# A change to a kernel

A Trainium2 kernel in raw Bass. Each change is traced through the code before it is run; then its result is given, and at the end why.

## The inputs

From the reference program:

~~~python
D_MODEL = 1024
BATCH = 1
SEQ = 256
DEPTH = 2
CONV_CH = D_MODEL // 2
CONV_WIDTH = 31
DIFF_QK_DIM = 64
DIFF_V_DIM = 2 * DIFF_QK_DIM
DIFF_HEADS = D_MODEL // 256
MOBA_HEAD_DIM = 64
MOBA_HEADS = D_MODEL // 128
MOBA_BLOCK = 256
MOBA_TOPK = 3
MOBA_Q_CHUNK = 32
ATTN_Q_BLOCK = 128
D_FF = 4 * D_MODEL
ROPE_THETA = 10000.0
N_BRANCHES = 3
LN_EPS = 1e-5
NEG = -1e30
DEEPNORM_ALPHA = (2.0 * DEPTH) ** 0.25
DEEPNORM_BETA = (8.0 * DEPTH) ** -0.25
COLS_CONV = 2 * CONV_CH
COLS_DIFF_QK = 2 * DIFF_HEADS * DIFF_QK_DIM
COLS_DIFF_V = DIFF_HEADS * DIFF_V_DIM
COLS_MOBA = MOBA_HEADS * MOBA_HEAD_DIM
COLS_GATE = N_BRANCHES * D_MODEL
IN_COLS = COLS_CONV + 2 * COLS_DIFF_QK + COLS_DIFF_V + 3 * COLS_MOBA + COLS_GATE
DEPTH_2 = 1
N_HEADS = 8
HEAD_DIM = 64
ATTN_WIDTH = N_HEADS * HEAD_DIM
KV_RANK = 128
IDX_HEADS = 8
IDX_DIM = 64
TOPK_MAX = 256
Q_BLOCK = 128
CHUNK = 128
GMLP_GROUPS = 4
GMLP_GROUP_DIM = 128
GMLP_WIDTH = GMLP_GROUPS * GMLP_GROUP_DIM
NUM_BUCKETS = 32
def setup_inputs(seed=0):
    out = dict(first_inputs(seed))
    for name, value in second_inputs(seed + 1).items():
        if name != "x":
            out[name + "_2"] = value
    return out
def setup_inputs(seed=0):
    import zlib
    import numpy as np
    out = dict(_drawn_inputs(seed))
    spreads = {}
    factors = {'b_gate': 5.037,
     'conv_b': 4.14,
     'conv_ln_g': 10.295,
     'conv_ln_b': 4.185,
     'lam_q1': 5.681,
     'lam_k1': 2.8,
     'lam_q2': 3.899,
     'lam_k2': 5.542,
     'diff_subln_g': 4.717,
     'b_ff1': 3.237,
     'kv_norm_g_2': 64.0,
     'ln_v_g_2': 162.52,
     'ln_v_b_2': 63.808,
     'b_spatial_2': 143.972,
     'norm1_g_2': 3.248,
     'norm2_g_2': 16.386,
     'router_group_b_2': 20.917,
     'router_expert_b_2': 50.815,
     'final_norm_g_2': 200.0,
     'rel_bias_2': 5.256}
    for name, (base, spread) in spreads.items():
        noise = np.random.default_rng([zlib.crc32(name.encode()), seed]).standard_normal(out[name].shape)
        drawn = base * np.exp(spread * noise) if base else spread * noise
        out[name] = __import__('jax').numpy.asarray(drawn.astype(out[name].dtype))
    for name, factor in factors.items():
        out[name] = (out[name] * factor).astype(out[name].dtype)
    return out
~~~

## The kernel

This version passes the check below. Parts that the changes do not touch are left out, as marked.

~~~python
import math
from contextlib import ExitStack
import numpy as np
import concourse.bass as bass
from concourse import mybir
F32, F32R, I32 = mybir.dt.float32, mybir.dt.float32r, mybir.dt.int32
ALU, ACT, AX = mybir.AluOpType, mybir.ActivationFunctionType, mybir.AxisListType
P = 128
T = 256
TT = T // P
D = 1024
KC = D // P
BANK = 512
NEG = -1e30
LAYERS = 2
CONV_CH, CONV_W = 512, 31
CC = CONV_CH // P
PAD = CONV_W - 1
# ... lines 19 to 21 left out
LN_EPS = 1e-5
HD = 64
TASKS = 16
# ... lines 25 to 35 stand in the diff
C_CB, C_CG, C_CBT, C_GB, C_F1 = 0, 4, 8, 12, 36
C_CW = 68
C_ALL = C_CW + CONV_W * CC
def unit_cols(u):
    return 12 * P if U_BR <= u < U_WO else UCOLS
N_HEADS, KV_RANK, TOPK, EPS = 8, 128, 64, 1e-6
# ... lines 42 to 56 left out
def raw_inc(u):
    return 48 if U_BR <= u % UNITS < U_WO else 16
def raw_count(u):
# ... lines 60 to 66 stand in the diff
    shape[axis] = n
    return a.broadcast_to(shape)
def build(nc, t, out):
    ctx = ExitStack()
    with ctx:
        def sb(name, shape, dt=F32):
            return ctx.enter_context(nc.sbuf_tensor(name, shape, dt))
        def sem(name):
            return ctx.enter_context(nc.semaphore(name))
        raw = sb("raw", [P, RAW, UCOLS])
        with ExitStack() as dense:
            w_hi = dense.enter_context(nc.sbuf_tensor("w_hi", [P, SPLIT, UCOLS], F32R))
            w_lo = dense.enter_context(nc.sbuf_tensor("w_lo", [P, SPLIT, UCOLS], F32R))
# ... lines 80 to 82 left out
        br_hi = sb("br_hi", [P, 3, CC, T], F32R)
        br_lo = sb("br_lo", [P, 3, CC, T], F32R)
# ... lines 85 to 89 left out
        cv = sb("cv", [P, CC, T])
        hpad = sb("hpad", [P, CC, PAD + T])
        rope = sb("rope", [P, 3, 512])
        E = sb("E", [P, 2, 2, T])
        pT = sb("pT", [P, 512])
        o_nat = sb("o_nat", [P, TT, 4, P])
        qkT = sb("qkT", [P, 4, 4, T])
        vv = sb("vv", [P, 2, TT, 512])
# ... lines 98 to 100 left out
        ident = sb("ident", [P, P])
        ones = sb("ones", [P, P])
        alpha = sb("alpha", [P, 1])
        mask = sb("mask", [P, P])
        rot = sb("rot", [P, 4, TT, HD])
        prm_all = sb("prm_all", [P, LAYERS, C_ALL])
        prm = sb("prm", [P, C_ALL])
        gsub = sb("gsub", [P, LAYERS, P])
        linit = sb("linit", [P, 2, LAYERS])
        lamv = sb("lamv", [P, 4, LAYERS * HD])
        lams = sb("lams", [P, 2, LAYERS])
        nlam = sb("nlam", [P, LAYERS])
        row_cw = E[0:CONV_W * CC].rearrange("p s i t -> p (s i t)")[:, 0:LAYERS * P].rearrange("p (l c) -> p l c", l=LAYERS)
# ... lines 114 to 125 stand in the diff
        ACC, PT_B, O_B, TB, UB = 0, 2, 3, 4, 5
        hn = gT[:, 16:24, :].rearrange("p (a c) t -> p a (c t)", a=TT)
# ... lines 128 to 208 left out
        summed, shifted = sem("summed"), sem("shifted")
        dve_link2 = sem("dve_link2")
        raw_in = [sem(f"raw_in{s}") for s in range(RAW)]
        hi_done, split_done, unit_done = sem("hi_done"), sem("split_done"), sem("unit_done")
        evac_a, evac_d = sem("evac_a"), sem("evac_d")
        const_in, bcast_in, x_in, lnb1_in, lnb2_in = sem("const_in"), sem("bcast_in"), sem("x_in"), sem("lnb1_in"), sem("lnb2_in")
        setup_p, setup_mm, setup_c, lam_sum, lam_exp = sem("setup_p"), sem("setup_mm"), sem("setup_c"), sem("lam_sum"), sem("lam_exp")
        PRM_ROWS, T5_ROW = 1, 2
        xT_done, xT_hid, xT_lod = sem("xT_done"), sem("xT_hid"), sem("xT_lod")
        x_scaled, tile_done, x_out = sem("x_scaled"), sem("tile_done"), sem("x_out")
        rotated, roped, qk_T, qk_copied = sem("rotated"), sem("roped"), sem("qk_T"), sem("qk_copied")
# ... lines 220 to 233 stand in the diff
        def rows(ap, k):
            return ap.rearrange("l (k p) n -> p (l k) n", p=P), k
        w_in, w_in_k = rows(t["w_in"], KC)
        w_br = [rows(t[n], CC)[0] for n in ("w_conv_out", "w_diff_out", "w_moba_out")]
        w_o, w_o_k = rows(t["w_o"], KC)
        w_f1, w_f1_k = rows(t["w_ff1"], KC)
        w_f2, w_f2_k = rows(t["w_ff2"], D_FF // P)
        def unit3(ring, slot, k, n):
# ... lines 242 to 247 stand in the diff
        def moe_counts(r, i):
            def plus(count, per_round, per_turn):
# ... lines 250 to 314 left out
        def latent_dve(dve, kind, s):
            a, p = s // 4, s % 4
            if kind == "output":
                dve.wait_ge(a2_hi, s + 1)
                nc.vector.tensor_tensor(br_lo[:, 0, p, a * P:(a + 1) * P], ps[:, TB, 0:P], br_hi[:, 0, p, a * P:(a + 1) * P].bitcast(F32), ALU.subtract).then_inc(a2_lo, 1)
        @block.sync
        def _(sp):
            sp.dma_start(x_nat[:], t["x"].rearrange("o (a p) d -> p (o a) d", p=P)).then_inc(x_in, 16)
            def load(base, u, dst, src):
                sp.wait_ge(split_done, base + u + 1)
                sp.dma_start(dst, src).then_inc(raw_in[u % RAW], 16)
            with sp.Fori(0, LAYERS) as l:
                base = l * UNITS
# ... lines 328 to 334 stand in the diff
                        for i, name in enumerate(("ln1_g", "ln1_b", "b_ff2")):
                            sp.dma_start(lnb[:, i, :], t[name][bass.ds(l, 1), :].rearrange("o d -> (o d)").partition_broadcast(P)).then_inc(lnb1_in, 16)
                for c in range(KC):
                    u = U_BR + c
                    sp.wait_ge(split_done, base + u + 1)
                    for b in range(3):
                        sp.dma_start(unit3(raw, u % RAW, 12, P)[:, b * CC:(b + 1) * CC, :],
                                     w_br[b][:, bass.ds(l * CC, CC), c * P:(c + 1) * P]).then_inc(raw_in[u % RAW], 16)
# ... lines 343 to 426 left out
        def _(pool):
            links = [0]
            def link(ins, base=0):
                links[0] += 1
                ins.then_inc(pool_link, 1)
                pool.wait_ge(pool_link, base + links[0])
# ... lines 433 to 440 left out
            alphas = bc(alpha[:], 1, TT).broadcast_to([P, TT, D])
            with pool.Fori(0, LAYERS) as l:
                links[0] = 0
                base = l * POOL_LINKS
# ... lines 445 to 458 stand in the diff
                        pool.wait_ge(xT_done, l * 8 + 8)
                        link(nc.gpsimd.tensor_tensor(x_nat[:], x_nat[:], alphas, ALU.mult), base)
                        nc.gpsimd.tensor_tensor(x_nat[:], x_nat[:], bc(lnb[:, 2, :], 1, TT), ALU.add).then_inc(x_scaled, 1)
            assert links[0] == POOL_LINKS
# ... lines 463 to 501 left out
        def _(act):
            links = [0]
            def link(ins, base=0):
                links[0] += 1
                ins.then_inc(act_link, 1)
                act.wait_ge(act_link, base + links[0])
# ... lines 508 to 536 left out
            with act.Fori(0, LAYERS) as l:
                links[0] = 0
                base, lbase = l * UNITS, l * ACT_LINKS
# ... lines 540 to 545 left out
                def make_xT(k):
                    for b in range(4):
                        act.wait_ge(xT_done, l * 8 + k * 4 + b + 1)
                        nc.scalar.activation(xT_hi[:, 2 * b:2 * b + 2, :], ps[:, ACC + b, :].rearrange("p (c t) -> p c t", c=2), ACT.Copy).then_inc(xT_hid, 1)
                act.wait_ge(x_out, l * 2 * TT + 1)
                nc.scalar.activation(prm[:], prm_all[:, bass.ds(l, 1), :].rearrange("p o c -> p (o c)"), ACT.Copy).then_inc(prm_cur, 1)
                make_xT(0)
                act.wait_ge(prm_cur, l + 1)
                for u in range(U_BR):
# ... lines 555 to 566 stand in the diff
                    elif u >= U_GATE:
                        for c in range(2):
# ... lines 569 to 626 stand in the diff
                    nc.scalar.activation(xT_hi[:, c, :], mix[:, c % 2, 0, :], ACT.Copy, scale=0.5).then_inc(m_hi, 1)
                for k in range(3):
# ... lines 629 to 805 left out
        def _(dve):
            links = [0]
            def link(ins, base=0):
# ... lines 809 to 820 stand in the diff
                nc.vector.tensor_tensor(w_lo[:, u % SPLIT, 0:n], raw[:, u % RAW, 0:n], w_hi[:, u % SPLIT, 0:n].bitcast(F32), ALU.subtract).then_inc(split_done, 1)
            dve.sem_inc(split_done, RAW_CREDIT)
            split(0, 0)
# ... lines 824 to 828 left out
            nc.vector.tensor_reduce(lams[:], pairs[:, 0].rearrange("p a (l d) -> p a l d", l=LAYERS), AX.X, ALU.add).then_inc(lam_sum, 1)
# ... lines 830 to 832 left out
            link(nc.vector.tensor_tensor(nlam[:], lams[:, 1, :], lams[:, 0, :], ALU.subtract))
            link(nc.vector.tensor_tensor(nlam[:], nlam[:], linit[:, 0, :], ALU.subtract))
            first_links = links[0]
# ... lines 836 to 844 stand in the diff
                        nc.vector.tensor_tensor(xT_lo[:, 2 * b:2 * b + 2, :], ps[:, ACC + b, :].rearrange("p (c t) -> p c t", c=2),
                                                xT_hi[:, 2 * b:2 * b + 2, :].bitcast(F32), ALU.subtract).then_inc(xT_lod, 1)
                def layer_norm(k, u):
                    dve.wait_ge(x_scaled, l * 2 + k + 1)
                    for a in range(TT):
# ... lines 850 to 853 left out
                        for h in range(2):
                            cols = slice(h * BANK, (h + 1) * BANK)
# ... lines 856 to 870 left out
                    for a in range(TT):
                        link(nc.vector.scalar_tensor_tensor(out=x_nat[:, a, :], in0=x_nat[:, a, :], scalar=mv[:, a, 0:1], in1=lnb[:, 0, :], op0=ALU.subtract, op1=ALU.mult), lbase)
                        nc.vector.scalar_tensor_tensor(out=x_nat[:, a, :], in0=x_nat[:, a, :], scalar=nw[:, 1, a:a + 1], in1=lnb[:, 1, :], op0=ALU.mult, op1=ALU.add).then_inc(x_out, 1)
                make_xT(0)
# ... lines 875 to 904 stand in the diff
                        q = 0 if n // 2 in (0, 2) else 2
                        x = ps[:, UB + u % 3, :].rearrange("p (a h d) -> p a h d", a=TT, d=HD)
                        r1 = rope[:, n % 2, :].rearrange("p (a h d) -> p a h d", a=TT, d=HD)
                        r2 = rope[:, 2, :].rearrange("p (a h d) -> p a h d", a=TT, d=HD)
                        dve.wait_ge(unit_done, base + u + 1 + SPLIT_CREDIT)
                        if n >= 2:
                            dve.wait_ge(qk_T, l * 8 + n - 1)
# ... lines 912 to 966 stand in the diff
                for c in range(KC):
                    u = U_BR + c
# ... lines 969 to 1013 left out
            def then(ins):
                n2[0] += 1
                ins.then_inc(dve_link2, 1)
                dve.wait_ge(dve_link2, n2[0])
# ... lines 1018 to 1042 left out
            def add_product(u):
                for a in range(TT):
# ... lines 1045 to 1048 left out
                    for h in range(2):
                        cols = slice(h * BANK, (h + 1) * BANK)
                        last = nc.vector.tensor_tensor(x_nat[:, a, cols], x_nat[:, a, cols], ps[:, ACC + 2 * a + h, :], ALU.add)
                    last.then_inc(x_out, 1)
            def top_keys(a, part):
                nk = P * (a + 1)
                x, work, tmp, m8 = idx[:, a, 0:nk], cv[:, 2, 0:nk], cv[:, 3, 0:nk], nw[:, 0, :]
                diag = x[:, nk - P:nk]
# ... lines 1057 to 1060 left out
                if part < 2:
                    for r in range(TOPK // 16 - 1):
                        then(nc.vector.max(m8, work))
                        then(nc.vector.match_replace(work, m8, work, -3.0e38))
                    return
# ... lines 1066 to 1077 stand in the diff
            rms_rows(0, hn, lnb[:, 0, :])
            make_xT2(0)
            split2(G2 + 1)
            def probabilities(s):
# ... lines 1082 to 1085 left out
                nc.vector.tensor_tensor(e, e, bc(rs2[:, s % 4, :], 2, nk), ALU.mult).then_inc(s2_prob, 1)
# ... lines 1087 to 1254 left out
            def moe_round(r):
# ... lines 1256 to 1291 left out
                for h in range(2):
                    dve.wait_ge(scattered[h], plus(PAIRS, PAIRS, 2))
                    for a in range(TT):
                        cols = slice(h * BANK, (h + 1) * BANK)
# ... lines 1296 to 1305 left out
        def _(pe):
# ... lines 1307 to 1312 left out
            def transposed(u, bank, xT, ready=None, between=None):
                w = weights(u, KC, 256)
                for c in range(2):
                    if between is not None and c == 1:
                        between()
                    for k in range(KC):
                        if ready is not None and c == 0 and k % 2 == 0:
                            pe.wait_ge(xT_lod, ready + (k // 2 + 1))
                        cols = slice(c * P, (c + 1) * P)
# ... lines 1322 to 1353 left out
            with pe.Fori(0, LAYERS) as l:
                base = l * UNITS
                def ready(u):
                    pe.wait_ge(split_done, base + u + 1 + RAW_CREDIT)
                def make_xT(k):
                    for a in range(TT):
# ... lines 1360 to 1363 left out
                        for c in range(KC):
                            last = nc.tensor.transpose(ps[:, ACC + c // 2, (c % 2) * T + a * P:(c % 2) * T + (a + 1) * P], x_nat[:, a, c * P:(c + 1) * P], ident[:])
                            if a == TT - 1 and c % 2 == 1:
# ... lines 1367 to 1379 stand in the diff
                    if s >= 1:
                        pe.wait_ge(probT_copied, l * TASKS + s)
                    for i in range(1 if s < 8 else 2):
                        for b in range(s % 2 + 1):
                            last = nc.tensor.transpose(ps[:, PT_B, (2 * i + b) * P:(2 * i + b + 1) * P], E[:, s % 2, i, b * P:(b + 1) * P], ident[:])
                    last.then_inc(probT_done, 1)
                def values(s):
# ... lines 1387 to 1404 stand in the diff
                    ready(u)
                    if u >= 3:
                        v = u - 3
                        if v in U_QK:
                            pe.wait_ge(rotated, l * 8 + U_QK.index(v) + 1)
                        else:
                            pe.wait_ge(evac_a, l * EV_A + evac_before(v + 1)[0])
                    if u in U_QK or u in U_V:
# ... lines 1413 to 1418 stand in the diff
                        if n >= 1:
                            pe.wait_ge(qk_copied, l * 8 + n)
                        for c in range(2):
# ... lines 1422 to 1454 stand in the diff
                    u = U_BR + c
                    ready(u)
                    w = weights(u, 12, P)
# ... lines 1458 to 1469 stand in the diff
                    last.then_inc(unit_done, 1)
                for k in range(4):
# ... lines 1472 to 1475 left out
                def ff2(j, u, i=0, jj=None, start=False, stop=False):
                    pe.wait_ge(split_done, base + i * 4 + (u + 1 + RAW_CREDIT))
# ... lines 1478 to 1504 left out
            def small(w, half):
                n = 2 * (w - X_IX) + half
                if 0 <= n < 8:
# ... lines 1508 to 1513 left out
                    for i in range(2):
                        part = slice(i * HD, (i + 1) * HD)
# ... lines 1516 to 1518 left out
                if 0 <= n < 4:
# ... lines 1520 to 1523 left out
                    for i in range(2):
                        part = slice(i * HD, (i + 1) * HD)
# ... lines 1526 to 1713 left out
    scale = np.float32(HD ** -0.5)
# ... lines 1715 to 1738 left out
~~~

## The check

Each version is built for the chip and then run in the instruction-level simulator with its race detector on. The run must end, and the outputs must be finite and agree with the reference within bounds. A version can fail by a data race, a semaphore race, a deadlock, NaN or inf, wrong values, a read of memory that it has not written, or a refusal by the build. The simulator fills memory that was never written with NaN and refuses most reads of bytes that still belong to an earlier tile.

## Change 1, to the kernel above

~~~diff
--- before.py
+++ after.py
@@ -25,11 +25,12 @@
 U_QK = (4, 5, 6, 7, 10, 11, 12, 13)
 U_V = (8, 9, 14, 15)
 U_GATE = 16
+COLS_OF = (0, 2, 1, 3) + tuple(range(4, 28))
+CONV_TAPS = {2: 8, 3: 8, 4: 4, 5: 4, 6: 4, 7: 4, 8: 9, 9: 9, 10: 5, 11: 5, 12: 5, 13: 5, 14: 8, 15: 8, 16: 8, 17: 8, 18: 8, 19: 8, 20: 6}
 U_BR = 28
 U_WO = U_BR + KC
 U_FF = U_WO + 4
 UNITS = U_FF + 2 * FFJ
-U_POOL = (4, 10, 16, 18, 20)
 RAW, SPLIT = 4, 2
 RAW_CREDIT, SPLIT_CREDIT = RAW, SPLIT
 UCOLS = 2048
@@ -60,7 +61,7 @@
     return sum(raw_inc(v) for v in range(u % RAW, u + 1, RAW))
 RAW_INCS = [raw_count(UNITS - RAW + s) for s in range(RAW)]
 CONSTS, BCASTS = 11 * 16, 6 * 16
-POOL_LINKS, ACT_LINKS, DVE_LINKS = 1, 1, 115
+POOL_LINKS, ACT_LINKS, DVE_LINKS = 1, 1, 99
 def bc(ap, axis, n):
     a = ap.unsqueeze(axis)
     shape = list(a.shape)
@@ -114,12 +115,11 @@
         row_v = pT[0:C_CW, 0:LAYERS * P].rearrange("p (l c) -> p l c", l=LAYERS)
         nm = sb("nm", [P, 2, 2])
         rs = sb("rs", [P, 2, 2])
-        rr = sb("rr", [P, 2])
+        rr = sb("rr", [P, 4, 2])
         ss = sb("ss", [P, TT * 4])
         st = sb("st", [P, TT, 2, 6])
         mv = sb("mv", [P, TT, 2])
         nmr = sb("nmr", [P, TT])
-        counted = sb("counted", [1, 1])
         nw = sb("nw", [P, 3, 8])
         junk = lamv[:, 0, :]
         ps = ctx.enter_context(nc.psum_tensor("ps", [P, 8, BANK], F32))
@@ -220,14 +220,14 @@
         prm_cur, conv_link = sem("prm_cur"), sem("conv_link")
         csum_done, c_dev, c_sq, c_norm, c_tanh, c_silu, c_hi, c_lo = [sem(x) for x in (
             "csum_done", "c_dev", "c_sq", "c_norm", "c_tanh", "c_silu", "c_hi", "c_lo")]
-        score_done, neg_max, exp_done, prob_done = sem("score_done"), sem("neg_max"), sem("exp_done"), sem("prob_done")
+        score_done, neg_max, exp_done, prob_done, inv_done = sem("score_done"), sem("neg_max"), sem("exp_done"), sem("prob_done"), sem("inv_done")
         probT_done, probT_copied, pv_done, pv_copied, moba_lo = [sem(x) for x in (
             "probT_done", "probT_copied", "pv_done", "pv_copied", "moba_lo")]
         o_normed, oT_done, oT_hid, oT_lod = sem("o_normed"), sem("oT_done"), sem("oT_hid"), sem("oT_lod")
         mixed, m_hi, m_lo = sem("mixed"), sem("m_hi"), sem("m_lo")
         ff_sq, ff_hi, ff_lo = sem("ff_sq"), sem("ff_hi"), sem("ff_lo")
         dve_link, act_link, pool_link = sem("dve_link"), sem("act_link"), sem("pool_link")
-        stored, pool_lo = sem("stored"), sem("pool_lo")
+        stored = sem("stored")
         block = ctx.enter_context(nc.Block())
         def split_counts(g):
             return LAYERS * RAW_INCS[g % RAW] + sum(16 * LOADS.get(v - G2, 1) for v in range(G2 + (g - G2) % RAW, g + 1, RAW))
@@ -242,6 +242,10 @@
             return ring[:, slot, 0:k * n].rearrange("p (k n) -> p k n", k=k)
         def evac_before(u):
             return len([v for v in range(u) if v not in U_QK]), len([v for v in range(u) if v in U_QK])
+        def score(s):
+            return ps[:, 0:2, (s % 2) * T:(s % 2 + 1) * T]
+        def value(s):
+            return ps[:, O_B, (s % 2) * P:(s % 2 + 1) * P]
         EV_A = U_BR - len(U_QK) + FFJ
         EV_D = len(U_QK) + KC
         EV_A_IN = U_BR - len(U_QK)
@@ -328,7 +332,7 @@
                 for u in range(U_BR):
                     if u == 2:
                         sp.wait_ge(const_in, CONSTS)
-                    load(base, u, unit3(raw, u % RAW, KC, 256), w_in[:, bass.ds(l * KC, KC), u * 256:(u + 1) * 256])
+                    load(base, u, unit3(raw, u % RAW, KC, 256), w_in[:, bass.ds(l * KC, KC), COLS_OF[u] * 256:(COLS_OF[u] + 1) * 256])
                     if u == 12:
                         sp.wait_ge(x_out, l * 2 * TT + 1)
                         sp.wait_ge(z_stored, 16)
@@ -445,14 +449,6 @@
                 pool.wait_ge(xT_done, l * 8 + 4)
                 pool.wait_ge(x_in, 16)
                 nc.gpsimd.tensor_tensor(x_nat[:], x_nat[:], alphas, ALU.mult).then_inc(x_scaled, 1)
-                for u in range(U_BR):
-                    if u in U_QK:
-                        n = U_QK.index(u)
-                        pool.wait_ge(rotated, l * 8 + n + 1)
-                        nc.gpsimd.tensor_tensor(rope[:, n % 2, :], rope[:, n % 2, :], rope[:, 2, :], ALU.add).then_inc(roped, 1)
-                    if u + 2 in U_POOL:
-                        pool.wait_ge(hi_done, l * UNITS + u + 3)
-                        nc.gpsimd.tensor_tensor(w_lo[:, u % SPLIT, :], raw[:, (u + 2) % RAW, :], w_hi[:, u % SPLIT, :].bitcast(F32), ALU.subtract).then_inc(pool_lo, 1)
                 for k in range(2):
                     if k == 0:
                         pool.wait_ge(lnb1_in, l * 48 + 48)
@@ -555,12 +551,22 @@
                     split_hi(u + 2)
                     bank = ps[:, UB + u % 3, :]
                     two = bank.rearrange("p (c t) -> p c t", c=2)
+                    sc = u - 10
+                    if 0 <= sc < TASKS:
+                        act.wait_ge(neg_max, l * TASKS + sc + 1)
+                        if sc >= 2:
+                            act.wait_ge(probT_done, l * TASKS + sc - 1)
+                        nk = P * (sc % 2 + 1)
+                        for i in range(2):
+                            last = nc.scalar.activation(E[:, sc % 2, i, 0:nk], score(sc)[:, i, 0:nk], ACT.Exp,
+                                                        bias=nm[:, sc % 2, i:i + 1], accum_out=rs[:, sc % 2, i:i + 1])
+                        last.then_inc(exp_done, 1)
                     if u not in U_QK:
                         act.wait_ge(unit_done, base + u + 1 + SPLIT_CREDIT)
-                    if u < 2:
-                        nc.scalar.activation(cv[:, 2 * u:2 * u + 2, :], two, ACT.Copy, scale=0.5).then_inc(evac_a, 1)
-                    elif u < 4:
-                        nc.scalar.activation(hpad[:, 2 * u - 4:2 * u - 2, PAD:], two, ACT.Tanh, scale=0.5).then_inc(evac_a, 1)
+                    if u in (0, 2):
+                        nc.scalar.activation(cv[:, u:u + 2, :], two, ACT.Copy, scale=0.5).then_inc(evac_a, 1)
+                    elif u in (1, 3):
+                        nc.scalar.activation(hpad[:, u - 1:u + 1, PAD:], two, ACT.Tanh, scale=0.5).then_inc(evac_a, 1)
                     elif u in U_V:
                         n = U_V.index(u)
                         nc.scalar.activation(vv[:, n // 2, :, 256 * (n % 2):256 * (n % 2) + 256], two, ACT.Copy).then_inc(evac_a, 1)
@@ -569,58 +575,54 @@
                             g = 2 * (u - U_GATE) + c
                             last = nc.scalar.activation(gT[:, g, :], two[:, c, :], ACT.Tanh, scale=0.5, bias=prm[:, C_GB + g:C_GB + g + 1])
                         last.then_inc(evac_a, 1)
+                    sn = u - 11
+                    if 8 <= sn < TASKS:
+                        act.wait_ge(inv_done, l * 8 + sn - 7)
+                        nk = P * (sn % 2 + 1)
+                        for i in range(2):
+                            last = nc.scalar.activation(E[:, sn % 2, i, 0:nk], E[:, sn % 2, i, 0:nk], ACT.Copy, scale=rr[:, sn % 4, i:i + 1])
+                        last.then_inc(prob_done, 1)
                     if u - 2 in U_QK:
                         n = U_QK.index(u - 2)
                         act.wait_ge(qk_T, l * 8 + n + 1)
                         nc.scalar.activation(qkT[:, n // 2, 2 * (n % 2):2 * (n % 2) + 2, :], ps[:, TB, :].rearrange("p (c t) -> p c t", c=2), ACT.Copy).then_inc(qk_copied, 1)
-                    s = u - 10
-                    if 0 <= s < TASKS:
-                        act.wait_ge(neg_max, l * TASKS + s + 1)
-                        if s >= 2:
-                            act.wait_ge(probT_done, l * TASKS + s - 1)
-                        nk = P * (s % 2 + 1)
-                        for i in range(2):
-                            last = nc.scalar.activation(E[:, s % 2, i, 0:nk], ps[:, i, 0:nk], ACT.Exp,
-                                                        bias=nm[:, s % 2, i:i + 1], accum_out=rs[:, s % 2, i:i + 1])
-                        last.then_inc(exp_done, 1)
-                    s = u - 12
-                    if 0 <= s < TASKS:
-                        act.wait_ge(probT_done, l * TASKS + s + 1)
-                        if s >= 1:
-                            act.wait_ge(pv_done, l * TASKS + s)
-                        nk = P * (s % 2 + 1)
-                        if s < 8:
+                    st_ = u - 12
+                    if 0 <= st_ < TASKS:
+                        act.wait_ge(probT_done, l * TASKS + st_ + 1)
+                        if st_ >= 1:
+                            act.wait_ge(pv_done, l * TASKS + st_)
+                        nk = P * (st_ % 2 + 1)
+                        if st_ < 8:
                             nc.scalar.activation(pT[:, 0:nk], ps[:, PT_B, 0:nk], ACT.Copy).then_inc(probT_copied, 1)
                         else:
                             nc.scalar.activation(pT[:].rearrange("p (i k) -> p i k", i=2)[:, :, 0:nk],
                                                  ps[:, PT_B, :].rearrange("p (i k) -> p i k", i=2)[:, :, 0:nk], ACT.Copy).then_inc(probT_copied, 1)
-                    for s in (u - 13,) + ((TASKS - 1,) if u == U_BR - 1 else ()):
-                        if not 0 <= s < TASKS:
+                    for sv in (u - 13,) + ((TASKS - 1,) if u == U_BR - 1 else ()):
+                        if not 0 <= sv < TASKS:
                             continue
-                        a, h = s % 2, (s % 8) // 2
-                        act.wait_ge(pv_done, l * TASKS + s + 1)
-                        o = ps[:, O_B, 0:P]
-                        if s < 8:
-                            nc.scalar.activation(o_nat[:, a, h, :], o, ACT.Copy)
-                            nc.scalar.activation(junk, o, ACT.Square, accum_out=ss[:, a * 4 + h:a * 4 + h + 1]).then_inc(pv_copied, 1)
+                        a, h = sv % 2, (sv % 8) // 2
+                        act.wait_ge(pv_done, l * TASKS + sv + 1)
+                        if sv < 8:
+                            nc.scalar.activation(o_nat[:, a, h, :], value(sv), ACT.Copy, scale=rr[:, sv % 4, 0:1])
+                            nc.scalar.activation(junk, value(sv), ACT.Square, scale=rr[:, sv % 4, 0:1], accum_out=ss[:, a * 4 + h:a * 4 + h + 1]).then_inc(pv_copied, 1)
                         else:
-                            nc.scalar.activation(br_hi[:, 2, h, a * P:(a + 1) * P], o, ACT.Copy).then_inc(pv_copied, 1)
-                    if u == 19:
+                            nc.scalar.activation(br_hi[:, 2, h, a * P:(a + 1) * P], value(sv), ACT.Copy).then_inc(pv_copied, 1)
+                    if u == 22:
                         act.wait_ge(c_dev, l + 1)
                         nc.scalar.activation(hpad[:, :, PAD:], cv[:], ACT.Square).then_inc(c_sq, 1)
-                    if u == 22:
+                    if u == 25:
                         act.wait_ge(c_norm, l + 1)
                         for c in range(CC):
                             last = nc.scalar.activation(cv[:, c, :], cv[:, c, :], ACT.Identity, scale=prm[:, C_CG + c:C_CG + c + 1], bias=prm[:, C_CBT + c:C_CBT + c + 1])
                         link(last, lbase)
                         nc.scalar.activation(hpad[:, :, PAD:], cv[:], ACT.Tanh).then_inc(c_tanh, 1)
-                    if u == 23:
+                    if 24 <= u < 28:
+                        h = u - 24
+                        act.wait_ge(oT_done, l * 4 + h + 1)
+                        nc.scalar.activation(br_hi[:, 1, h, :], ps[:, TB, 0:T], ACT.Copy).then_inc(oT_hid, 1)
+                    if u == 27:
                         act.wait_ge(c_silu, l + 1)
                         nc.scalar.activation(br_hi[:, 0], cv[:], ACT.Copy).then_inc(c_hi, 1)
-                    if u in (24, 25):
-                        r = u - 24
-                        act.wait_ge(oT_done, l * 2 + r + 1)
-                        nc.scalar.activation(br_hi[:, 1, 2 * r:2 * r + 2, :], ps[:, TB, :].rearrange("p (c t) -> p c t", c=2), ACT.Copy).then_inc(oT_hid, 1)
                 for c in range(KC):
                     split_hi(U_BR + c + 2)
                     act.wait_ge(mixed, l * KC + c + 1)
@@ -809,12 +811,16 @@
                 links[0] += 1
                 ins.then_inc(dve_link, 1)
                 dve.wait_ge(dve_link, base + links[0])
+            def rsqrt_seed(v, y, base):
+                link(nc.vector.tensor_scalar(y.bitcast(I32), v.bitcast(I32), -0.5, float(0x5F3759DF), ALU.mult, ALU.add), base)
+            def rsqrt_step(v, y, z, base):
+                link(nc.vector.tensor_tensor(z, y, y, ALU.mult), base)
+                link(nc.vector.scalar_tensor_tensor(out=z, in0=z, scalar=-0.5, in1=v, op0=ALU.mult, op1=ALU.mult), base)
+                link(nc.vector.scalar_tensor_tensor(out=y, in0=z, scalar=1.5, in1=y, op0=ALU.add, op1=ALU.mult), base)
             def rsqrt(v, y, z, base):
-                link(nc.vector.tensor_scalar(y.bitcast(I32), v.bitcast(I32), -0.5, float(0x5F3759DF), ALU.mult, ALU.add), base)
+                rsqrt_seed(v, y, base)
                 for _ in range(3):
-                    link(nc.vector.tensor_tensor(z, y, y, ALU.mult), base)
-                    link(nc.vector.scalar_tensor_tensor(out=z, in0=z, scalar=-0.5, in1=v, op0=ALU.mult, op1=ALU.mult), base)
-                    link(nc.vector.scalar_tensor_tensor(out=y, in0=z, scalar=1.5, in1=y, op0=ALU.add, op1=ALU.mult), base)
+                    rsqrt_step(v, y, z, base)
             def split(base, u, n=UCOLS, i=None):
                 turn = (base + u) if i is None else (base + i + u)
                 dve.wait_ge(hi_done, turn + 1)
@@ -836,9 +842,10 @@
             with dve.Fori(0, LAYERS) as l:
                 links[0] = first_links
                 base, lbase = l * UNITS, l * DVE_LINKS
+                conv = [(k, 2 * pair + c) for pair in range(2) for k in range(CONV_W) for c in range(2)]
+                assert sum(CONV_TAPS.values()) == len(conv)
                 def conv_taps(u):
-                    return min(len(conv), sum(7 if v in U_QK else 10 for v in range(4, u)))
-                conv = [(k, c) for k in range(CONV_W) for c in range(CC)]
+                    return sum(n for v, n in CONV_TAPS.items() if v < u)
                 def make_xT(k):
                     for b in range(4):
                         dve.wait_ge(xT_hid, l * 8 + k * 4 + b + 1)
@@ -875,30 +882,29 @@
                 split(base, 1)
                 dve.wait_ge(prm_cur, l + 1)
                 for u in range(U_BR):
-                    if u + 2 not in U_POOL:
-                        split(base, u + 2, unit_cols(u + 2))
+                    s = u - 10
+                    if 0 <= s < TASKS:
+                        dve.wait_ge(score_done, l * TASKS + s + 1)
+                        nk = P * (s % 2 + 1)
+                        diag = score(s)[:, :, nk - P:nk]
+                        link(nc.vector.tensor_tensor(diag, diag, bc(mask[:], 1, 2), ALU.add), lbase)
+                        nc.vector.tensor_reduce(nm[:, s % 2, :], score(s)[:, :, 0:nk], AX.X, ALU.max, negate=True).then_inc(neg_max, 1)
+                    split(base, u + 2, unit_cols(u + 2))
                     s = u - 11
                     if 0 <= s < TASKS:
                         nk = P * (s % 2 + 1)
                         e = E[:, s % 2, :, 0:nk]
+                        r = rr[:, s % 4, :]
                         dve.wait_ge(exp_done, l * TASKS + s + 1)
-                        link(nc.vector.reciprocal(rr[:], rs[:, s % 2, :]), lbase)
                         if s < 8:
-                            link(nc.vector.tensor_tensor(rr[:, 1:2], rr[:, 1:2], nlam[:, bass.ds(l, 1)], ALU.mult), lbase)
-                            link(nc.vector.tensor_scalar(e[:, 1], e[:, 1], rr[:, 1:2], None, ALU.mult), lbase)
-                            nc.vector.scalar_tensor_tensor(out=e[:, 0], in0=e[:, 0], scalar=rr[:, 0:1], in1=e[:, 1], op0=ALU.mult, op1=ALU.add).then_inc(prob_done, 1)
+                            link(nc.vector.reciprocal(r, rs[:, s % 2, :]), lbase)
+                            link(nc.vector.scalar_tensor_tensor(out=r[:, 1:2], in0=r[:, 1:2], scalar=rs[:, s % 2, 0:1], in1=nlam[:, bass.ds(l, 1)], op0=ALU.mult, op1=ALU.mult), lbase)
+                            nc.vector.scalar_tensor_tensor(out=e[:, 0], in0=e[:, 1], scalar=r[:, 1:2], in1=e[:, 0], op0=ALU.mult, op1=ALU.add).then_inc(prob_done, 1)
                         else:
-                            nc.vector.tensor_tensor(e, e, bc(rr[:], 2, nk), ALU.mult).then_inc(prob_done, 1)
-                    s = u - 10
-                    if 0 <= s < TASKS:
-                        dve.wait_ge(score_done, l * TASKS + s + 1)
-                        nk = P * (s % 2 + 1)
-                        diag = ps[:, 0:2, nk - P:nk]
-                        link(nc.vector.tensor_tensor(diag, diag, bc(mask[:], 1, 2), ALU.add), lbase)
-                        nc.vector.tensor_reduce(nm[:, s % 2, :], ps[:, 0:2, 0:nk], AX.X, ALU.max, negate=True).then_inc(neg_max, 1)
-                    if u in (2, 3):
+                            nc.vector.reciprocal(r, rs[:, s % 2, :]).then_inc(inv_done, 1)
+                    if u in (1, 3):
                         dve.wait_ge(evac_a, l * EV_A + u + 1)
-                        cs = slice(2 * u - 4, 2 * u - 2)
+                        cs = slice(u - 1, u + 1)
                         link(nc.vector.scalar_tensor_tensor(out=hpad[:, cs, PAD:], in0=hpad[:, cs, PAD:], scalar=1.0, in1=cv[:, cs, :], op0=ALU.add, op1=ALU.mult), lbase)
                     if u in U_QK:
                         n = U_QK.index(u)
@@ -912,55 +918,55 @@
                         if n >= 1:
                             dve.wait_ge(roped, l * 8 + n)
                         half = HD // 2
-                        for a in range(TT):
-                            nc.vector.tensor_tensor(r1[:, a], x[:, a], bc(rot[:, q, a, :], 1, 4), ALU.mult)
-                            nc.vector.tensor_tensor(r2[:, a, :, 0:half], x[:, a, :, half:HD], bc(rot[:, q + 1, a, 0:half], 1, 4), ALU.mult)
-                            last = nc.vector.tensor_tensor(r2[:, a, :, half:HD], x[:, a, :, 0:half], bc(rot[:, q + 1, a, half:HD], 1, 4), ALU.mult)
-                        last.then_inc(rotated, 1)
+                        nc.vector.tensor_tensor(r1, x, bc(rot[:, q], 2, 4), ALU.mult)
+                        nc.vector.tensor_tensor(r2[:, :, :, 0:half], x[:, :, :, half:HD], bc(rot[:, q + 1, :, 0:half], 2, 4), ALU.mult)
+                        nc.vector.tensor_tensor(r2[:, :, :, half:HD], x[:, :, :, 0:half], bc(rot[:, q + 1, :, half:HD], 2, 4), ALU.mult).then_inc(rotated, 1)
+                        dve.wait_ge(rotated, l * 8 + n + 1)
+                        nc.vector.tensor_tensor(rope[:, n % 2, :], rope[:, n % 2, :], rope[:, 2, :], ALU.add).then_inc(roped, 1)
                     for n in range(conv_taps(u), conv_taps(u + 1)):
                         k, c = conv[n]
-                        w = prm[:, C_CW + n:C_CW + n + 1]
+                        w = prm[:, C_CW + k * CC + c:C_CW + k * CC + c + 1]
                         if k == 0:
                             nc.vector.tensor_scalar(cv[:, c, :], hpad[:, c, 0:T], w, prm[:, C_CB + c:C_CB + c + 1], ALU.mult, ALU.add).then_inc(conv_link, 1)
                         else:
-                            dve.wait_ge(conv_link, l * len(conv) + n - CC + 1)
+                            dve.wait_ge(conv_link, l * len(conv) + n - 1)
                             nc.vector.scalar_tensor_tensor(out=cv[:, c, :], in0=hpad[:, c, k:k + T], scalar=w, in1=cv[:, c, :], op0=ALU.mult, op1=ALU.add).then_inc(conv_link, 1)
-                    for s in (u - 13,) + ((TASKS - 1,) if u == U_BR - 1 else ()):
-                        if 8 <= s < TASKS:
-                            a, h = s % 2, (s % 8) // 2
-                            dve.wait_ge(pv_copied, l * TASKS + s + 1)
-                            nc.vector.tensor_tensor(br_lo[:, 2, h, a * P:(a + 1) * P], ps[:, O_B, 0:P],
-                                                    br_hi[:, 2, h, a * P:(a + 1) * P].bitcast(F32), ALU.subtract).then_inc(moba_lo, 1)
-                    if u + 2 in U_POOL:
-                        dve.wait_ge(pool_lo, l * len(U_POOL) + U_POOL.index(u + 2) + 1)
-                        nc.vector.memset(counted[:], 0.0).then_inc(split_done, 1)
-                    if u == 19:
+                    if u == 21:
                         dve.wait_ge(csum_done, l * 2 + 1)
-                        nc.vector.scalar_tensor_tensor(out=cv[:], in0=bc(ps[:, TB, 0:T], 1, CC), scalar=-1.0 / CONV_CH, in1=cv[:], op0=ALU.mult, op1=ALU.add).then_inc(c_dev, 1)
-                    if u == 21:
-                        dve.wait_ge(csum_done, l * 2 + 2)
-                        v, y, z = (rope[:, 0, 0:T], rope[:, 1, 0:T], rope[:, 2, 0:T])
-                        link(nc.vector.tensor_scalar(v, ps[:, TB, T:2 * T], 1.0 / CONV_CH, LN_EPS, ALU.mult, ALU.add), lbase)
-                        rsqrt(v, y, z, lbase)
-                        nc.vector.tensor_tensor(cv[:], cv[:], bc(y, 1, CC), ALU.mult).then_inc(c_norm, 1)
-                    if u == 23:
-                        dve.wait_ge(c_tanh, l + 1)
-                        nc.vector.scalar_tensor_tensor(out=cv[:], in0=hpad[:, :, PAD:], scalar=1.0, in1=cv[:], op0=ALU.add, op1=ALU.mult).then_inc(c_silu, 1)
-                    if u == 24:
-                        dve.wait_ge(c_hi, l + 1)
-                        nc.vector.tensor_tensor(br_lo[:, 0], cv[:], br_hi[:, 0].bitcast(F32), ALU.subtract).then_inc(c_lo, 1)
+                        nc.vector.scalar_tensor_tensor(out=cv[:], in0=bc(ps[:, TB, T:2 * T], 1, CC), scalar=-1.0 / CONV_CH, in1=cv[:], op0=ALU.mult, op1=ALU.add).then_inc(c_dev, 1)
                     if u == 22:
                         dve.wait_ge(pv_copied, l * TASKS + 8)
                         link(nc.vector.tensor_scalar(nw[:, 0, :], ss[:], 1.0 / P, LN_EPS, ALU.mult, ALU.add), lbase)
                         rsqrt(nw[:, 0, :], nw[:, 1, :], nw[:, 2, :], lbase)
                         heads = o_nat[:].rearrange("p a h d -> p (a h) d")
                         link(nc.vector.tensor_tensor(heads, heads, bc(nw[:, 1, :], 2, P), ALU.mult), lbase)
+                    if u == 23:
                         nc.vector.tensor_tensor(heads, heads, bc(gsub[:, bass.ds(l, 1), :].rearrange("p o d -> p (o d)"), 1, 8), ALU.mult).then_inc(o_normed, 1)
-                    if u in (24, 25):
-                        r = u - 24
-                        dve.wait_ge(oT_hid, l * 2 + r + 1)
-                        nc.vector.tensor_tensor(br_lo[:, 1, 2 * r:2 * r + 2, :], ps[:, TB, :].rearrange("p (c t) -> p c t", c=2),
-                                                br_hi[:, 1, 2 * r:2 * r + 2, :].bitcast(F32), ALU.subtract).then_inc(oT_lod, 1)
+                        dve.wait_ge(csum_done, l * 2 + 2)
+                        v, y, z = (rope[:, 0, 0:T], rope[:, 1, 0:T], rope[:, 2, 0:T])
+                        link(nc.vector.tensor_scalar(v, ps[:, TB, T:2 * T], 1.0 / CONV_CH, LN_EPS, ALU.mult, ALU.add), lbase)
+                        rsqrt_seed(v, y, lbase)
+                        rsqrt_step(v, y, z, lbase)
+                    if u == 24:
+                        rsqrt_step(v, y, z, lbase)
+                        rsqrt_step(v, y, z, lbase)
+                        nc.vector.tensor_tensor(cv[:], cv[:], bc(y, 1, CC), ALU.mult).then_inc(c_norm, 1)
+                    if u == 26:
+                        dve.wait_ge(c_tanh, l + 1)
+                        nc.vector.scalar_tensor_tensor(out=cv[:], in0=hpad[:, :, PAD:], scalar=1.0, in1=cv[:], op0=ALU.add, op1=ALU.mult).then_inc(c_silu, 1)
+                    for s in (u - 14,) + ((TASKS - 2, TASKS - 1) if u == U_BR - 1 else ()):
+                        if 8 <= s < TASKS:
+                            a, h = s % 2, (s % 8) // 2
+                            dve.wait_ge(pv_copied, l * TASKS + s + 1)
+                            nc.vector.tensor_tensor(br_lo[:, 2, h, a * P:(a + 1) * P], value(s),
+                                                    br_hi[:, 2, h, a * P:(a + 1) * P].bitcast(F32), ALU.subtract).then_inc(moba_lo, 1)
+                    if 24 <= u < 28:
+                        h = u - 24
+                        dve.wait_ge(oT_hid, l * 4 + h + 1)
+                        nc.vector.tensor_tensor(br_lo[:, 1, h, :], ps[:, TB, 0:T], br_hi[:, 1, h, :].bitcast(F32), ALU.subtract).then_inc(oT_lod, 1)
+                    if u == 27:
+                        dve.wait_ge(c_hi, l + 1)
+                        nc.vector.tensor_tensor(br_lo[:, 0], cv[:], br_hi[:, 0].bitcast(F32), ALU.subtract).then_inc(c_lo, 1)
                 def mixed_lo(c):
                     dve.wait_ge(m_hi, l * KC + c + 1)
                     nc.vector.scalar_tensor_tensor(out=xT_lo[:, c, :], in0=mix[:, c % 2, 0, :], scalar=0.5, in1=xT_hi[:, c, :].bitcast(F32), op0=ALU.mult, op1=ALU.subtract).then_inc(m_lo, 1)
@@ -1066,12 +1072,12 @@
                 then(nc.vector.max(m8, work))
                 least = m8[:, 7:8]
                 then(nc.vector.tensor_scalar(tmp, x, least, None, ALU.is_gt))
-                then(nc.vector.tensor_reduce(rr[:, 0:1], tmp, AX.X, ALU.add))
-                then(nc.vector.tensor_scalar(rr[:, 1:2], rr[:, 0:1], -1.0, float(TOPK), ALU.mult, ALU.add))
+                then(nc.vector.tensor_reduce(rr[:, 0, 0:1], tmp, AX.X, ALU.add))
+                then(nc.vector.tensor_scalar(rr[:, 0, 1:2], rr[:, 0, 0:1], -1.0, float(TOPK), ALU.mult, ALU.add))
                 then(nc.vector.tensor_scalar(work, x, least, None, ALU.is_equal))
                 sel = selm[:, a, 0:nk]
                 then(nc.vector.tensor_tensor_scan(sel, ones[:, 0:1].broadcast_to([P, nk]), work, 0.0, ALU.mult, ALU.add))
-                then(nc.vector.scalar_tensor_tensor(out=work, in0=sel, scalar=rr[:, 1:2], in1=work, op0=ALU.is_le, op1=ALU.mult))
+                then(nc.vector.scalar_tensor_tensor(out=work, in0=sel, scalar=rr[:, 0, 1:2], in1=work, op0=ALU.is_le, op1=ALU.mult))
                 then(nc.vector.tensor_tensor(tmp, tmp, work, ALU.add))
                 then(nc.vector.tensor_scalar(sel, tmp, -NEG, NEG, ALU.mult, ALU.add))
                 nc.vector.tensor_tensor(sel[:, nk - P:nk], sel[:, nk - P:nk], mask[:], ALU.add).then_inc(sel_ready, 1)
@@ -1367,13 +1373,13 @@
                                 last.then_inc(xT_done, 1)
                 def scores(s):
                     pe.wait_ge(qk_copied, l * 8 + (4 if s < 8 else 8))
-                    if s >= 1:
-                        pe.wait_ge(exp_done, l * TASKS + s)
+                    if s >= 2:
+                        pe.wait_ge(exp_done, l * TASKS + s - 1)
                     kind, c, a = 2 * (s // 8), (s % 8) // 2, s % 2
                     nk = P * (a + 1)
                     for i in range(2):
                         part = slice(i * HD, (i + 1) * HD)
-                        last = nc.tensor.matmul(ps[:, i, 0:nk], qkT[part, kind, c, a * P:(a + 1) * P], qkT[part, kind + 1, c, 0:nk], start=True, stop=True)
+                        last = nc.tensor.matmul(score(s)[:, i, 0:nk], qkT[part, kind, c, a * P:(a + 1) * P], qkT[part, kind + 1, c, 0:nk], start=True, stop=True)
                     last.then_inc(score_done, 1)
                 def prob_transposes(s):
                     pe.wait_ge(prob_done, l * TASKS + s + 1)
@@ -1387,18 +1393,18 @@
                     a, h = s % 2, (s % 8) // 2
                     pe.wait_ge(probT_copied, l * TASKS + s + 1)
                     pe.wait_ge(evac_a, l * EV_A + evac_before((U_V[1] if s < 8 else U_V[3]) + 1)[0])
-                    if 1 <= s < 9:
-                        pe.wait_ge(pv_copied, l * TASKS + s)
-                    elif s >= 9:
-                        pe.wait_ge(moba_lo, l * 8 + s - 8)
-                    cols = slice(0, P)
+                    if 2 <= s < 10:
+                        pe.wait_ge(pv_copied, l * TASKS + s - 1)
+                    elif s >= 10:
+                        pe.wait_ge(moba_lo, l * 8 + s - 9)
+                    o = value(s)
                     for i in range(1 if s < 8 else 2):
                         for b in range(a + 1):
                             p = pT[:, (2 * i + b) * P:(2 * i + b + 1) * P]
                             if s < 8:
-                                last = nc.tensor.matmul(ps[:, O_B, cols], p, vv[:, 0, b, h * P:(h + 1) * P], start=b == 0, stop=b == a)
+                                last = nc.tensor.matmul(o, p, vv[:, 0, b, h * P:(h + 1) * P], start=b == 0, stop=b == a)
                             else:
-                                last = nc.tensor.matmul(ps[i * HD:(i + 1) * HD, O_B, cols], vv[:, 1, b, (2 * h + i) * HD:(2 * h + i + 1) * HD], p, start=b == 0, stop=b == a)
+                                last = nc.tensor.matmul(o[i * HD:(i + 1) * HD], vv[:, 1, b, (2 * h + i) * HD:(2 * h + i + 1) * HD], p, start=b == 0, stop=b == a)
                     last.then_inc(pv_done, 1)
                 make_xT(0)
                 for u in range(U_BR):
@@ -1413,6 +1419,12 @@
                         natural(u, UB + u % 3, xT)
                     else:
                         transposed(u, UB + u % 3, xT, l * 8 if u == 0 else None)
+                    if 0 <= u - 10 < TASKS:
+                        scores(u - 10)
+                    if 0 <= u - 12 < TASKS:
+                        prob_transposes(u - 12)
+                    if 0 <= u - 13 < TASKS:
+                        values(u - 13)
                     if u - 2 in U_QK:
                         n = U_QK.index(u - 2)
                         pe.wait_ge(roped, l * 8 + n + 1)
@@ -1422,33 +1434,24 @@
                             for a in range(TT):
                                 last = nc.tensor.transpose(ps[:, TB, c * T + a * P:c * T + (a + 1) * P], rope[:, n % 2, a * 256 + c * P:a * 256 + (c + 1) * P], ident[:])
                         last.then_inc(qk_T, 1)
-                    if 0 <= u - 10 < TASKS:
-                        scores(u - 10)
-                    if 0 <= u - 12 < TASKS:
-                        prob_transposes(u - 12)
-                    if 0 <= u - 13 < TASKS:
-                        values(u - 13)
-                    if u == 19:
+                    if u == 21:
                         pe.wait_ge(conv_link, (l + 1) * CONV_W * CC)
                         pe.wait_ge(qk_copied, l * 8 + 8)
                         for c in range(CC):
-                            last = nc.tensor.matmul(ps[:, TB, 0:T], ones[:], cv[:, c, :], start=c == 0, stop=c == CC - 1)
+                            last = nc.tensor.matmul(ps[:, TB, T:2 * T], ones[:], cv[:, c, :], start=c == 0, stop=c == CC - 1)
                         last.then_inc(csum_done, 1)
-                    if u == 20:
+                    if u == 23:
                         pe.wait_ge(c_sq, l + 1)
                         for c in range(CC):
                             last = nc.tensor.matmul(ps[:, TB, T:2 * T], ones[:], hpad[:, c, PAD:], start=c == 0, stop=c == CC - 1)
                         last.then_inc(csum_done, 1)
-                    if u in (24, 25):
-                        r = u - 24
+                    if 24 <= u < 28:
+                        h = u - 24
                         pe.wait_ge(o_normed, l + 1)
-                        if r == 0:
-                            pe.wait_ge(c_norm, l + 1)
-                        else:
-                            pe.wait_ge(oT_lod, l * 2 + 1)
-                        for c in range(2):
-                            for a in range(TT):
-                                last = nc.tensor.transpose(ps[:, TB, c * T + a * P:c * T + (a + 1) * P], o_nat[:, a, 2 * r + c, :], ident[:])
+                        if h >= 1:
+                            pe.wait_ge(oT_lod, l * 4 + h)
+                        for a in range(TT):
+                            last = nc.tensor.transpose(ps[:, TB, a * P:(a + 1) * P], o_nat[:, a, h, :], ident[:])
                         last.then_inc(oT_done, 1)
                 values(TASKS - 1)
                 for c in range(KC):
@@ -1458,12 +1461,11 @@
                     b0 = 4 + 2 * (c % 2)
                     if c == 0:
                         pe.wait_ge(evac_a, l * EV_A + EV_A_IN)
-                        pe.wait_ge(oT_lod, l * 2 + 2)
                     if c >= 2:
                         pe.wait_ge(evac_d, l * KC + c - 1)
-                    for b in range(3):
+                    for b in (1, 2, 0):
                         if c == 0:
-                            pe.wait_ge(*((c_lo, l + 1), (oT_lod, l * 2 + 2), (moba_lo, l * 8 + 8))[b])
+                            pe.wait_ge(*((c_lo, l + 1), (oT_lod, l * 4 + 4), (moba_lo, l * 8 + 8))[b])
                         o = ps[:, b0 + b // 2, (b % 2) * T:(b % 2 + 1) * T]
                         for k in range(CC):
                             last = mm3(o, [x[:, b * CC + k, :] for x in w], [x[:, b, k, :] for x in (br_hi, br_lo)], k == 0, k == CC - 1)
~~~

### Trace

1. The hunks, in order.
- Constants: `COLS_OF`, `CONV_TAPS` added, `U_POOL` dropped; `DVE_LINKS` 115 → 99.
- Buffers: `rr` becomes [P,4,2]; `counted` goes.
- Semaphores: `inv_done` added, `pool_lo` dropped.
- Helpers: `score(s)` is half-columns of banks 0 and 1; `value(s)` is a 128-column slice of bank 3.
- SP: the column order of the first units.
- Pool: the rope add and the low split are removed.
- ACT: exp moves earlier; a probability scale for s ≥ 8; output scaled by `rr`; conv and oT stages move.
- DVE: mask and max before the split, new differential algebra, whole-tile rope, paired conv taps, later `moba_lo`, oT per head.
- `top_keys`: `rr[:, 0, ...]`.
- PE: `scores` and `values` wait one task less, csum moves to TB columns T:2T, oT uses TB 0:T, branch order is 1, 2, 0.

2. Columns. Units 0..3 load column blocks 0, 2, 1, 3. u=0 fills `cv[0:2]`, u=1 `hpad[0:2]`, u=2 `cv[2:4]`, u=3 `hpad[2:4]`. DVE at u=1 and u=3 uses `slice(u - 1, u + 1)` after `evac_a` u+1. Value and gate pair correctly.

3. Taps. 8+8, 4·4, 9·2, 5·4, 8·6, 6 = 124 = 31·4. First trip n=0,1 has k=0 and no wait. n=2 waits for 1, so n=0 is finished. Middle: n=62 starts channel 2 at u=13 (60 taps precede it), after unit 3 is merged. n=64 waits for 63, covering n=62. Last: n=123 waits for 122, covering n=121. The weight column `k * CC + c` is right. Closed.

4. Links. For s < 8, three links become two (−8); for s ≥ 8, one becomes none (−8). 115 − 16 = 99. The split of `rsqrt` into seed and three steps keeps ten links. Closed.

5. Differential values. `r1 = rs0/rs1 · nlam`, `e0 = e1·r1 + e0`, and the product is scaled by `r0 = 1/rs0` in both Copy and Square. This equals the former result. Does ACT read `rr[:, s % 4]` before it is overwritten? DVE writes slot s+4 after `exp_done` of task s+4 at ACT trip s+14; ACT read task s at trip s+13. Closed, since the Trainium skill's PSUM page gives ScalarE a strict FIFO. `rs[:, s % 2]` is rewritten by exp(s+2), which waits for `probT_done` of s, after DVE's reads. Closed.

6. `prob_done` now has two incrementers. DVE posts tasks 0..7, ACT 8..15. ACT's first waits for `inv_done` l·8+1, which DVE posts after task 7's product on its in-order queue. The next layer's DVE post waits for an `exp_done` issued after ACT's task 15. No two posts swap. E's in-place scale for s ≥ 8 follows `inv_done`, hence `exp_done`. Closed.

7. Rope. `bc(rot[:, q], 2, 4)` is [P,2,4,64], matching `r1` and `x`; half slices are [P,2,4,32], three free dimensions. The add waits for `rotated` l·8+n+1, and the next rotation waits for `roped` and `qk_T`. All `split_done` increments now come from `split`. Closed.

8. Deadlock? Take u=20. PE runs unit 20 (split at DVE trip 18), scores(10) needs exp of task 8 (ACT 18), transposes(8) need `prob_done` 9 (ACT 19), values(7) needs `probT_copied` 8 (ACT 19). DVE's `score_done` wait before `split(22)` needs only PE 20. Last: PE `values(15)` waits for `moba_lo` 6, tasks 8..13; DVE at u=27 handles 13 before waiting for 14 and 15. PE's head 3 needs `oT_lod` 3, DVE trip 26. `c_norm` 24, `c_tanh` 25, `c_silu` 26, `c_hi` 27 run forward. No cycle.

9. `score(s)`: task 0 takes columns 0:256 of banks 0 and 1, task 1 columns 256:512 of the same banks. `scores(s)` now waits `exp_done, l * TASKS + s - 1`, which covers task s−2. Is task s−1's DVE mask and max, or ACT exp, ordered before the new matmuls by anything else? With s=5, u=15: PE waits for split 15 (DVE trip 13), the evacuation of unit 12 (`rotated`), and, in trip 14, `prob_done` of task 2 (DVE 13), `probT_copied` of 1 (ACT 13) and `roped` of unit 12. DVE touches task 4 at trip 14, ACT reads it at trip 14. No printed wait reaches either. PE may therefore write banks 0 and 1 while DVE reads and writes, or ACT reads, the other columns. The Trainium skill's PSUM page states that two engines in one bank and quadrant collide even at disjoint columns, with an error and wrong reads. The suspicion stands.

10. `value(s)`: tasks alternate columns 0:128 and 128:256 of bank 3. `values(s)` for s=5 waits `pv_copied` 4 (tasks 0..3) and `probT_copied` 6. ACT at u=17 posts the copy of task 5 and only then reads `value(4)`. So PE is released by the ACT instruction directly in front of ACT's read of the same bank. This pair is unordered and close in time. For moba tasks, ACT reading `value(s)` and DVE reading `value(s - 1)` meet in bank 3 too.

11. TB. DVE at u=23 posts `o_normed`, then reads `ps[:, TB, T:2 * T]`. PE at u=24 waits for `o_normed` and, for h=0, nothing of `c_norm`; it writes TB 0:T. Bytes are disjoint, the bank is one, the order is missing. The removed `c_norm` wait had supplied it, and so had `o_normed`, then posted after the TB read.

12. Accumulation bits. Does a start of one half harm another group? Each group closes before PE opens the next, and no group in these halves is left open. Branch order 1, 2, 0 is also sequential, with `unit_done` on the last. Closed.

13. Counts, values and progress all close. What these steps leave open is bank sharing between engines in banks 0, 1, 3 and 4. The earliest is the attention pipeline in layer 0, in banks 0 and 1 or bank 3, with TB later. If the race detector works by bytes alone, none of these would be reported; as the check judges races by bank, an unordered bank access is the forecast.

Verdict before the run: it fails with a data race (chance of passing: 38 in 100).

### Result

The version failed with a data race.

~~~text
PsumBankConflict: PSUM bank conflict (core 0): PE WRITE(ps) and the earlier DVE WRITE(ps) both use PSUM bank 0, partitions 0-31, and nothing orders them: the earlier instruction is DVE instruction #91 and engine PE is only synchronized with DVE instructions through #81.
Prior Instruction I-2756 : DVE TensorTensor wait:S[score_done]>=R[DVE_tmp_2753] out=[dt.float32@ps_set:[[4096, 128], [512, 2], [1, 128]]] in=[dt.float32@ps_set:[[4096, 128], [512, 2], [1, 128]], dt.float32@mask_set:[[128, 128], [0, 2], [1, 128]]] op=AluOpType.add  update:S[dve_link]++1
Current Instruction I-5595 :  PE Matmult wait:S[qk_copied]>=R[PE_tmp_4953] out=[dt.float32@ps_set+256:[[4096, 128], [1, 256]]] in=[dt.float32@qkT_set+1024:[[4096, 64], [1, 256]], dt.float32@qkT_set+128:[[4096, 64], [1, 128]]] start_tensor_calc=True stop_tensor_calc=True tile_size=(64, 128) tile_position=(0, 0) 
~~~

## Trying a fix

Step 9: in PSUM bank 0, I-5595, task 1's PE score matmul, is unordered after I-2756, DVE #91, task 0's mask add; PE knows DVE through #81. `s - 1` in the `exp_done` wait caused it. Steps 10 and 11 name the same slip in banks 3 and 4.

~~~diff
--- before.py
+++ after.py
@@ -932,4 +932,10 @@
                             dve.wait_ge(conv_link, l * len(conv) + n - 1)
                             nc.vector.scalar_tensor_tensor(out=cv[:, c, :], in0=hpad[:, c, k:k + T], scalar=w, in1=cv[:, c, :], op0=ALU.mult, op1=ALU.add).then_inc(conv_link, 1)
+                    for s in (u - 14,) + ((TASKS - 2, TASKS - 1) if u == U_BR - 1 else ()):
+                        if 8 <= s < TASKS:
+                            a, h = s % 2, (s % 8) // 2
+                            dve.wait_ge(pv_copied, l * TASKS + s + 1)
+                            nc.vector.tensor_tensor(br_lo[:, 2, h, a * P:(a + 1) * P], value(s),
+                                                    br_hi[:, 2, h, a * P:(a + 1) * P].bitcast(F32), ALU.subtract).then_inc(moba_lo, 1)
                     if u == 21:
                         dve.wait_ge(csum_done, l * 2 + 1)
@@ -942,8 +948,8 @@
                         link(nc.vector.tensor_tensor(heads, heads, bc(nw[:, 1, :], 2, P), ALU.mult), lbase)
                     if u == 23:
-                        nc.vector.tensor_tensor(heads, heads, bc(gsub[:, bass.ds(l, 1), :].rearrange("p o d -> p (o d)"), 1, 8), ALU.mult).then_inc(o_normed, 1)
                         dve.wait_ge(csum_done, l * 2 + 2)
                         v, y, z = (rope[:, 0, 0:T], rope[:, 1, 0:T], rope[:, 2, 0:T])
                         link(nc.vector.tensor_scalar(v, ps[:, TB, T:2 * T], 1.0 / CONV_CH, LN_EPS, ALU.mult, ALU.add), lbase)
+                        nc.vector.tensor_tensor(heads, heads, bc(gsub[:, bass.ds(l, 1), :].rearrange("p o d -> p (o d)"), 1, 8), ALU.mult).then_inc(o_normed, 1)
                         rsqrt_seed(v, y, lbase)
                         rsqrt_step(v, y, z, lbase)
@@ -955,10 +961,4 @@
                         dve.wait_ge(c_tanh, l + 1)
                         nc.vector.scalar_tensor_tensor(out=cv[:], in0=hpad[:, :, PAD:], scalar=1.0, in1=cv[:], op0=ALU.add, op1=ALU.mult).then_inc(c_silu, 1)
-                    for s in (u - 14,) + ((TASKS - 2, TASKS - 1) if u == U_BR - 1 else ()):
-                        if 8 <= s < TASKS:
-                            a, h = s % 2, (s % 8) // 2
-                            dve.wait_ge(pv_copied, l * TASKS + s + 1)
-                            nc.vector.tensor_tensor(br_lo[:, 2, h, a * P:(a + 1) * P], value(s),
-                                                    br_hi[:, 2, h, a * P:(a + 1) * P].bitcast(F32), ALU.subtract).then_inc(moba_lo, 1)
                     if 24 <= u < 28:
                         h = u - 24
@@ -1374,6 +1374,6 @@
                 def scores(s):
                     pe.wait_ge(qk_copied, l * 8 + (4 if s < 8 else 8))
-                    if s >= 2:
-                        pe.wait_ge(exp_done, l * TASKS + s - 1)
+                    if s >= 1:
+                        pe.wait_ge(exp_done, l * TASKS + s)
                     kind, c, a = 2 * (s // 8), (s % 8) // 2, s % 2
                     nk = P * (a + 1)
@@ -1394,8 +1394,8 @@
                     pe.wait_ge(probT_copied, l * TASKS + s + 1)
                     pe.wait_ge(evac_a, l * EV_A + evac_before((U_V[1] if s < 8 else U_V[3]) + 1)[0])
-                    if 2 <= s < 10:
-                        pe.wait_ge(pv_copied, l * TASKS + s - 1)
-                    elif s >= 10:
-                        pe.wait_ge(moba_lo, l * 8 + s - 9)
+                    if 1 <= s < 9:
+                        pe.wait_ge(pv_copied, l * TASKS + s)
+                    elif s >= 9:
+                        pe.wait_ge(moba_lo, l * 8 + s - 8)
                     o = value(s)
                     for i in range(1 if s < 8 else 2):
~~~

Each score or value write now follows every access of the preceding task in its bank, and `o_normed` follows the linked TB read. The tighter `moba_lo` wait would deadlock at u=23: PE `values(10)` needs task 9, which DVE handled behind `csum_done`. Moving that block ahead of the `csum_done` waits breaks the cycle. Link counts stay at 99. A conflict resting on left-out lines is the remaining risk; a pass is likely. Chance of passing: 83 in 100.

The patched version passed the check.

The pass confirms that the patched waits order the banks; it was not run on a chip. The patch cures the fault, giving up the overlap of neighbouring tasks that the halves were meant to allow; they still alternate, now without use. No run tested the bank 3 and bank 4 hunks alone. Two readings are false. One is "`s - 1` in the `exp_done` wait caused it": task 1 skips that wait altogether, by `if s >= 2`. The other is that step 11 names the same slip in bank 4. A `moba_lo` wait already ordered PE's write after DVE's read there, with or without the patch, so the `o_normed` hunk was not needed.

## Why change 1 failed

The deciding rule, from the Trainium skill's PSUM page, is that engines must be ordered per bank × 32-partition quadrant, so disjoint columns do not help. Before the change, `scores` waited `exp_done, l * TASKS + s` from s = 1, and exp follows `neg_max`, hence the mask and max. On a chip, accesses that overlap in time raise `PSUM_COLLISION`, with wrong reads and dropped VectorE writes.

The trace in hindsight. Step 9 decided it, with s = 5 as its example; the reported pair is s = 1, where no `exp_done` wait exists at all.

Step 3 is false in "n=62 starts channel 2 at u=13 (60 taps precede it)": 60 taps precede u = 12, which runs n = 60 to 64; 65 precede u = 13. Step 7 is false in "All `split_done` increments now come from `split`": `dve.sem_inc(split_done, RAW_CREDIT)` also posts.

The first run settles step 13's doubt: the detector judges by bank. Step 10 names further conflicts that it did not reach. The patched version has none of them: `values` waits for `pv_copied` or `moba_lo` of the previous task.

Step 11 is false in "the order is missing", and bank 4 in step 13's list falls with it. In the changed version PE issues `values(11)` at u = 24 before head 0, and it waits for `moba_lo` l·8+2. DVE posts that count with task 9 at u = 23, after the linked TB read.

To carry over. When a change double-buffers PSUM by halves of one bank and relaxes a wait by one task, check for each engine pair that the remaining waits still order every access to that bank and quadrant, starting with the first task that loses its wait altogether, here task 1.
